# A change to a kernel

A Trainium2 kernel in raw Bass for eight cores. Each change is traced through the code before it is run; then its result is given, and at the end why.

## The inputs

From the reference program:

~~~python
D_MODEL = 1024
BATCH = 16
SEQ = 2048
DEPTH = 1
HEAD_DIM = 64
HEADS_PER_GROUP = 8
DILATED_GROUPS = ((128, 1), (512, 4), (2048, 16))
N_ATTN_HEADS = HEADS_PER_GROUP * len(DILATED_GROUPS)
ATTN_QKV_WIDTH = N_ATTN_HEADS * HEAD_DIM
ATTN_OUT_WIDTH = HEADS_PER_GROUP * HEAD_DIM
N_FOURIER_GROUPS = 4
FOURIER_GROUP_DIM = 128
FOURIER_WIDTH = N_FOURIER_GROUPS * FOURIER_GROUP_DIM
D_FF = 4 * D_MODEL
NUM_BUCKETS = 32
REL_MAX_DISTANCE = 1024
Q_OFF = 0
K_OFF = Q_OFF + ATTN_QKV_WIDTH
V_OFF = K_OFF + ATTN_QKV_WIDTH
F_OFF = V_OFF + ATTN_QKV_WIDTH
GA_OFF = F_OFF + FOURIER_WIDTH
GF_OFF = GA_OFF + D_MODEL
IN_WIDTH = GF_OFF + D_MODEL
DEEPNORM_ALPHA = (2 * DEPTH) ** 0.25
DEEPNORM_BETA = (8 * DEPTH) ** -0.25
LN_EPS = 1e-5
NEG_INF = -1e30
def setup_inputs(seed: int = 0) -> dict:
    key = jax.random.key(seed)
    ks = jax.random.split(key, 16)
    f32 = jnp.float32
    nrm = lambda k, shape, scale: jax.random.normal(k, shape, f32) * scale
    return {
        "x": nrm(ks[0], (BATCH, SEQ, D_MODEL), 1.0),
        "rel_bias": nrm(ks[1], (NUM_BUCKETS, N_ATTN_HEADS), 0.1),
        "w_in": nrm(ks[2], (DEPTH, D_MODEL, IN_WIDTH), D_MODEL ** -0.5),
        "w_fourier_out": nrm(ks[3], (DEPTH, FOURIER_WIDTH, D_MODEL), DEEPNORM_BETA * FOURIER_WIDTH ** -0.5),
        "w_attn_out": nrm(ks[4], (DEPTH, ATTN_OUT_WIDTH, D_MODEL), DEEPNORM_BETA * ATTN_OUT_WIDTH ** -0.5),
        "w_out": nrm(ks[5], (DEPTH, D_MODEL, D_MODEL), DEEPNORM_BETA * D_MODEL ** -0.5),
        "ln1_g": 1.0 + nrm(ks[6], (DEPTH, D_MODEL), 0.02),
        "ln1_b": nrm(ks[7], (DEPTH, D_MODEL), 0.02),
        "w_up": nrm(ks[8], (DEPTH, D_MODEL, D_FF), D_MODEL ** -0.5),
        "b_up": nrm(ks[9], (DEPTH, D_FF), 0.02),
        "w_down": nrm(ks[10], (DEPTH, D_FF, D_MODEL), DEEPNORM_BETA * D_FF ** -0.5),
        "b_down": nrm(ks[11], (DEPTH, D_MODEL), 0.02),
        "ln2_g": 1.0 + nrm(ks[12], (DEPTH, D_MODEL), 0.02),
        "ln2_b": nrm(ks[13], (DEPTH, D_MODEL), 0.02),
    }
~~~

## The kernel

This version passes the check below. Parts that the changes do not touch are left out, as marked.

~~~python
import numpy as np
import ml_dtypes
import concourse.bass as bass
import concourse.mybir as mybir
from concourse.bass_utils import run_bass_kernel_spmd
F32 = mybir.dt.float32
BF16 = mybir.dt.bfloat16
AF = mybir.ActivationFunctionType
ALU = mybir.AluOpType
NCORES = 8
S = 2048
H = S // 2
# ... lines 13 to 22 left out
class Ev:
    def __init__(self, nc, name, table):
        self.sem = nc.alloc_semaphore(name)
        self.count = 0
        self.table = table.setdefault(name, {})
    def tick(self, key, by=1):
        self.count += by
        self.table[key] = self.count
        return by
    def at(self, key):
        return self.table.get(key, 1)
# ... lines 34 to 63 left out
    while pos < q0 + w:
        t = (pos + lead) // 256
        end = min(q0 + w, 256 * (t + 1) - lead)
        out.append((t, pos + lead - 256 * t, pos, end - pos))
        pos = end
    return out
def tiles_of(d, step):
    if d == 16:
        return (2 * step, 2 * step + 1)
    return (7, 8) if step == 7 else (step,)
WFC_AT = {(k, i): 4 * m + i // 2 for m, k in enumerate((3, 4, 6, 7)) for i in range(1, 8, 2)}
def dense_step(k, i):
    if k == 11:
        return ([("a1024",)] if i == 0 else []) + [("ab", i, 0), ("ab", i, 1)]
    extra = [("wfc", WFC_AT[k, i] // 2, WFC_AT[k, i] % 2)] if (k, i) in WFC_AT else []
    out = [("v", k + 1, c) for c in (2 * i, 2 * i + 1)] if k < 2 else []
    per = 2 if PAIRS[k][1] == 2 else 1
    for n in range(i * per, (i + 1) * per):
        kk, m = (k + 1, n + 2) if n < 6 else (k + 2, n - 6)
        if kk < 12:
            out.append(("proj", kk, m // 4, m % 4))
    return out + extra
def steps_of(k):
    return 4 if PAIRS[k][1] == 2 else 8
# ... lines 88 to 100 stand in the diff
        return nc.dram_tensor(name, list(shape), dt, kind="ExternalInput").ap()
    x_d = din("x", [NSEQ, S, D])
    wqk_d = din("wqk", [12, 2, 128, 8, 128])
    wv_d = din("wv", [3, 128, 8, 512])
    wft_d = din("wft", [128, 4, D])
    wg_d = din("wg", [16, 128, 8, 128])
    wao_d = din("wao", [128, 4, D])
    wfo_d = din("wfo", [128, 4, D])
    wout_d = din("wout", [128, 8, D])
    wup_d = din("wup", [8, 128, 8, 512])
    wdn_d = din("wdn", [8, 128, 8, 512])
    tab_d = din("tab", [128, TABC])
    dft_d = din("dft", [2, 2, 128, 8, 512], BF16)
    c1024_d = din("c1024", [1, S], BF16)
    alt_d = din("alt", [128, 2], BF16)
    ccsc_d = din("ccsc", [128, 130], BF16)
    identb_d = din("identb", [128, 128], BF16)
    identf_d = din("identf", [128, 128])
    pvec_d = din("pvec", [128, 72])
    g2b_d = din("g2b", [128, D])
    b2b_d = din("b2b", [128, D])
    row1_d = din("row1", [8, 3, 128])
    out_d = nc.dram_tensor("out", [NSEQ, S, D], F32, kind="ExternalOutput").ap()
    wout_s = nc.dram_tensor("wout_s", [128, 8 * D], BF16).ap()
# ... lines 125 to 131 left out
    def at(name, off, dtype, shape, parts=128):
        n = 1
        for v in shape:
            n *= v
        t = nc.alloc_sbuf_tensor_at(name, [parts, n], dtype, offset=SBUF0 + off)
        ap = t[:, :]
        if len(shape) == 1:
            return ap
        ax = ["a%d" % i for i in range(len(shape))]
        pat = "p (%s) -> p %s" % (" ".join(ax), " ".join(ax))
        return ap.rearrange(pat, **{ax[i]: shape[i] for i in range(1, len(shape))})
# ... lines 143 to 153 left out
    HERE, THERE = (17856, 180064), (180064, 17856)
# ... lines 155 to 157 left out
    rbc = [[at("rbc%d%d" % (s, i), THERE[s] + (20480, 24576, 8192, 12288)[i], F32, [H], parts=64) for i in range(4)]
# ... lines 159 to 167 left out
    attnT = at("attnT", 50624, BF16, [4, S])
# ... lines 169 to 179 left out
    acc = [at("acc0", 159936, F32, [2, S], parts=65), at("acc1", 67008, F32, [2, S], parts=65)]
# ... lines 181 to 199 left out
    def ev(name):
        return Ev(nc, name, table)
    cst_in = [ev("cst_in%d" % i) for i in range(6)]
    xs_in = [ev("xs_in%d" % i) for i in range(8)]
    tab_out, tab_back = ev("tab_out"), ev("tab_back")
    identb_in = ev("identb_in")
    wv_in = [ev("wv_in%d" % i) for i in range(2)]
    wqk_in = [ev("wqk_in%d" % i) for i in range(2)]
    tab_in, wft_in, wao_in, wfo_in, c1024_in, wout_in = (
        ev(n) for n in ("tab_in", "wft_in", "wao_in", "wfo_in", "c1024_in", "wout_in"))
    dft_in = [ev("dft_in%d" % i) for i in range(4)]
    wg_in = [ev("wg_in%d" % i) for i in range(2)]
    wup_in = [ev("wup_in%d" % i) for i in range(2)]
    wdn_in = [ev("wdn_in%d" % i) for i in range(5)]
    row_in = [ev("row_in%d" % i) for i in range(NROW)]
    g1a_in, c1_in, row1_in, row_out = ev("g1a_in"), ev("c1_in"), ev("row1_in"), ev("row_out")
    wout_cast = ev("wout_cast")
    wup_cast = [ev("wup_cast%d" % i) for i in range(8)]
    wdn_cast = [ev("wdn_cast%d" % i) for i in range(8)]
    den_out, den_in, rden_out, nyq_in = (ev(n) for n in ("den_out", "den_in", "rden_out", "nyq_in"))
    rden_in = [ev("rden_in%d" % i) for i in range(4)]
    out_done = [ev("out_done%d" % i) for i in range(NROW)]
    xtr, wfc_mm, v_mm, proj_mm, score, pv = (ev(n) for n in ("xtr", "wfc_mm", "v_mm", "proj_mm", "score", "pv"))
    f_mm, gate_mm, y_mm, mix_mm, h_tr, up_mm, down_mm = (
        ev(n) for n in ("f_mm", "gate_mm", "y_mm", "mix_mm", "h_tr", "up_mm", "down_mm"))
    a_x, a_wfc, a_v, a_proj, a_tab, a_exp, a_four, a_gate, a_norm, a_h, a_sq, a_o = (
        ev(n) for n in ("a_x", "a_wfc", "a_v", "a_proj", "a_tab", "a_exp", "a_four", "a_gate", "a_norm", "a_h",
                        "a_sq", "a_o"))
# ... lines 228 to 234 stand in the diff
    LAST_PV = (11, 7, 0)
    MSL = ((0, 128), (128, 256), (256, 260))
    def cs512(tq):
        return slice(tq * 512, (tq + 1) * 512)
    def on_act(key):
        return key[-1] % 2 == 0
    def tensor_program(pe):
        hold = [None] * 8
        turn = [0]
        def take(key, until, b=None):
            if b is None:
                b = turn[0] % 8
                turn[0] += 1
            if hold[b] is not None:
                pe.wait_ge(hold[b][0].sem, hold[b][0].at(hold[b][1]))
            hold[b] = until
            place[key] = b
            return bank[b]
        def x_tile(s, tt, b=None):
            i = tt % NXS[s]
            pe.wait_ge(xs_in[i].sem, xs_in[i].at((s, tt)))
            if s > 0 and tt == 0:
                pe.wait_ge(identb_in.sem, identb_in.at(s))
# ... lines 258 to 279 left out
        def proj_tile(s, k, which, tq, b=None):
# ... lines 281 to 284 left out
            for dc in range(8):
                ins = pe.matmul(bk[:, :], wqk[:, k % 2, which, dc, :], xT[s][:, dc, cs512(tq)],
# ... lines 287 to 322 left out
        def attention(s):
            sturn, oturn, dturn = [0], [0], [0]
            obank = {}
            def scores(k, i):
# ... lines 327 to 332 left out
                for e2 in range(2):
                    key = (s, k, i, e2)
                    bks.append(take(("score",) + key, (a_exp, key), sturn[0] % 4))
                    sturn[0] += 1
                for n, (c, q0, w, _, bcol) in enumerate(vs):
                    for e2 in range(2):
                        r = slice(64 * e2, 64 * e2 + 64)
                        ins = pe.matmul(bks[e2][:, bcol:bcol + w], qk[s][r, k % 2, 1, c * 128:(c + 1) * 128],
                                        qk[s][r, k % 2, 0, q0:q0 + w], start=n == 0, stop=False, skip_group_check=True)
                        if n == len(vs) - 1:
                            ins.then_inc(score.sem, score.tick((s, k, i, e2)))
            def values(k, i, par):
# ... lines 345 to 352 left out
                for part in range(2 if d == 16 else 1):
                    for e2 in range(2):
                        if part == 0:
                            pe.wait_ge(d_mul.sem, d_mul.at((s, k, i, e2)))
                        for (c, q0, w, _, bcol) in (vs[2 * part:2 * part + 2] if d == 16 else vs):
                            for t, col, pos, n in pieces_of(d, q0, w):
                                first = (k, t) not in obank
                                if first:
                                    obank[k, t] = take(("o", s, k, t), (d_acc, (s, k, t)), 4 + oturn[0] % 2)
                                    oturn[0] += 1
                                ins = pe.matmul(obank[k, t][0:65, 256 * e2 + col:256 * e2 + col + n],
                                                V[:, g, c, 2 * pp + e2, :],
                                                PT[s][:, par, e2, bcol + pos - q0:bcol + pos - q0 + n],
# ... lines 366 to 378 left out
        def fourier(s):
            pe.wait_ge(a_four.sem, a_four.at((s, "ab", 7, 1)))
            pe.wait_ge(c1024_in.sem, c1024_in.at(s))
            for kt in range(2):
                k0 = kt * 512
                pb = []
                for m in range(3):
                    key = (s, "p", kt, m)
                    pb.append(take(key, (a_four, (s, "nyq", kt) if m == 2 else (s, "psb", kt, m))))
                pe.wait_ge(dft_in[2 * kt].sem, dft_in[2 * kt].at(s))
                for c in range(8):
                    for m, (a, z) in enumerate(MSL):
                        pe.matmul(pb[m][0:z - a, :], AB[:, c, a:z], dftb[s][2 * kt][:, c, :], start=c == 0, stop=False)
                for m, (a, z) in enumerate(MSL):
                    ins = pe.matmul(pb[m][0:z - a, :], a1024[0:1, a:z], c1024[0:1, k0:k0 + 512], start=False, stop=True)
                    ins.then_inc(f_mm.sem, f_mm.tick((s, "p", kt, m)))
                qb = [take((s, "q", kt, m), (d_reft, (s, kt, m))) for m in range(2)]
                pe.wait_ge(dft_in[2 * kt + 1].sem, dft_in[2 * kt + 1].at(s))
                for c in range(8):
                    for m in range(2):
                        ins = pe.matmul(qb[m][:, :], AB[:, c, 260 + 128 * m:388 + 128 * m], dftb[s][2 * kt + 1][:, c, :],
                                        start=c == 0, stop=c == 7)
                        if c == 7:
                            ins.then_inc(f_mm.sem, f_mm.tick((s, "q", kt, m)))
            key = (s, "n")
            bk = take(key, (a_four, key))
            pe.wait_ge(cst_in[3].sem, cst_in[3].at(0))
            for c in range(9):
                for m, (a, z) in enumerate(MSL):
                    if c < 8:
                        pe.matmul(bk[0:z - a, m:m + 1], AB[:, c, a:z], alt[:, 0:1], start=c == 0 and m == 0,
                                  stop=False, skip_group_check=True)
                    else:
                        ins = pe.matmul(bk[0:z - a, m:m + 1], a1024[0:1, a:z], c1024[0:1, H:H + 1], start=False,
                                        stop=True, skip_group_check=True)
            ins.then_inc(f_mm.sem, f_mm.tick(key))
# ... lines 415 to 420 stand in the diff
                for tq in range(4):
                    for af in range(2):
                        key = (s, dc, tq, af)
                        bk = take(("gate",) + key, (a_gate, key))
                        for kc in range(8):
                            ins = pe.matmul(bk[:, :], wg[:, 2 * (dc % 2) + af, kc, :], xT[s][:, kc, cs512(tq)],
                                            start=kc == 0, stop=kc == 7)
                        ins.then_inc(gate_mm.sem, gate_mm.tick(key))
                    if dc == 0 and tq == 0:
                        pe.wait_ge(d_reft.sem, d_reft.at((s, 1, 1)))
                        pe.wait_ge(a_four.sem, a_four.at((s, "n")))
                        pe.wait_ge(nyq_in.sem, nyq_in.at(s))
                    for af, (w, y) in enumerate(((wao, attnT), (wfo, reft))):
                        key = (s, dc, tq, af)
                        bk = take(("y",) + key, (d_y, key))
                        for j in range(4):
                            ins = pe.matmul(bk[:, :], w[:, j, dc * 128:(dc + 1) * 128], y[:, j, cs512(tq)],
                                            start=j == 0, stop=j == 3)
                        ins.then_inc(y_mm.sem, y_mm.tick(key))
                    if dc == 7 and tq in (1, 2):
                        if tq == 1:
                            pe.wait_ge(wout_in.sem, wout_in.at(s))
                            pe.wait_ge(d_y.sem, d_y.at((s, 7, 0, "m")))
                        mix(s, 2 * tq - 2)
# ... lines 445 to 547 left out
    def scalar_program(act):
# ... lines 549 to 609 left out
                cosines_out(AB[:, c, 0:260], bank[place[key]][:, 0:260], key)
            else:
                copy(AB[:, c, 260:516], bank[place[key]][:, 0:256], a_four, key)
        def exps(s, n):
            k, i = STEPS[n]
            vs = [v for v in VIS[GROUPS[PAIRS[k][1]][1]] if v[3] == i]
            c0, c1 = min(v[4] for v in vs), max(v[4] + v[2] for v in vs)
            if n >= 2:
                kp, ip = STEPS[n - 2]
                act.wait_ge(pv.sem, pv.at((s, kp, ip, 1 if PAIRS[kp][1] == 2 else 0)))
            for e2 in range(2):
                key = (s, k, i, e2)
                act.wait_ge(score.sem, score.at(key))
                act.activation(out=PT[s][:, n % 2, e2, c0:c1], in_=bank[place[("score",) + key]][:, c0:c1],
                               func=AF.Exp).then_inc(a_exp.sem, a_exp.tick(key))
        def attention(s):
            exps(s, 0)
            for n, (k, i) in enumerate(STEPS):
                if n + 1 < len(STEPS):
                    exps(s, n + 1)
                for t in dense_step(k, i):
                    dict(v=v_out, proj=proj_out, wfc=wfc_out, a1024=a1024_out, ab=ab_out)[t[0]](s, *t[1:])
        def fourier(s):
            for kt in range(2):
# ... lines 634 to 639 stand in the diff
                for m in range(2):
                    copy(psb[:, 2 * kt + m, :], bank[place[s, "p", kt, m]][:, :], a_four, (s, "psb", kt, m))
            act.wait_ge(f_mm.sem, f_mm.at((s, "n")))
            act.wait_ge(d_attn.sem, d_attn.at((s, 3, 7)))
            bk = bank[place[s, "n"]]
            act.activation(out=nyq[s][:, H:H + 1], in_=bk[0:4, 2:3], func=AF.Copy)
            for ch in range(3):
                act.activation(out=reft[:, ch, H:H + 1], in_=bk[:, ch % 2:ch % 2 + 1], func=AF.Copy)
            copy(reft[:, 3, H:H + 1], bk[:, 1:2], a_four, (s, "n"))
        def merge(s):
            for dc in range(8):
                for tq in range(4):
                    n = dc * 4 + tq
                    for af in range(2):
                        key = (s, dc, tq, af)
                        act.wait_ge(gate_mm.sem, gate_mm.at(key))
                        if n >= 2:
                            act.wait_ge(d_y.sem, d_y.at((s, (n - 2) // 4, (n - 2) % 4, af)))
                        act.activation(out=gts[:, n % 2, af, :], in_=bank[place[("gate",) + key]][:, :],
                                       func=AF.Sigmoid).then_inc(a_gate.sem, a_gate.tick(key))
                    if dc == 7 and tq > 0:
                        for sub in ((0,), (1, 2), (3,))[tq - 1]:
                            norm(s, sub)
        def norm(s, tt):
# ... lines 664 to 710 left out
    def vector_program(dve):
# ... lines 712 to 717 left out
        def load_stage(s):
# ... lines 719 to 732 left out
            for which in range(2):
                for tq in (1, 3):
                    key = (s, 0, which, tq)
                    dve.wait_ge(proj_mm.sem, proj_mm.at(key))
                    src = bank[place[("proj",) + key]][:, :]
                    dst = qk[s][:, 0, which, tq * 512:(tq + 1) * 512]
                    if which == 0:
                        dve.tensor_scalar(out=dst, in0=src, scalar1=0.125, scalar2=None,
                                          op0=ALU.mult).then_inc(d_proj.sem, d_proj.tick(key))
                    else:
                        dve.tensor_copy(out=dst, in_=src).then_inc(d_proj.sem, d_proj.tick(key))
        def v_out(s, g, c):
            key = (s, g, c)
            dve.wait_ge(v_mm.sem, v_mm.at(key))
            dve.tensor_copy(out=V[:, g, c, :, 0:64],
                            in_=bank[place[("v",) + key]][:, :].rearrange("p (h e) -> p h e", h=8)
                            ).then_inc(d_v.sem, d_v.tick(key))
        def add_out(s, k, t):
            pp, g = PAIRS[k]
            d = GROUPS[g][1]
            L = S // d
            src = bank[place["o", s, k, t]][0:65, :].rearrange("p (e q) -> p e q", e=2)
            a = acc[pp % 2]
            if d == 16:
                dve.wait_ge(pv.sem, pv.at((s, k, t // 2, t % 2)))
            else:
# ... lines 759 to 765 stand in the diff
                dve.wait_ge(d_acc.sem, d_acc.at((s, k - 1, last_tile(k - 1))))
            def put(av, sv):
                if first:
                    return dve.tensor_copy(out=av, in_=sv)
                return dve.tensor_tensor(out=av, in0=sv, in1=av, op=ALU.add)
            if d == 16:
                av = a.rearrange("p e (n r) -> p e r n", r=16)[:, :, 2 * t:2 * t + 2, :]
                ins = put(av, src.rearrange("p e (r n) -> p e r n", r=2))
            else:
                pos, hi = max(0, 256 * t - 64), min(S, 256 * t + 192)
                while pos < hi:
                    end = min(hi, (pos // L + 1) * L)
                    col = pos + 64 - 256 * t
                    sv = src[:, :, col:col + end - pos]
                    if d == 1:
                        ins = put(a[:, :, pos:end], sv)
                    else:
                        r, l0 = pos // L, pos % L
                        ins = put(a.rearrange("p e (l r) -> p e r l", r=d)[:, :, r, l0:l0 + end - pos], sv)
                    pos = end
            ins.then_inc(d_acc.sem, d_acc.tick((s, k, t)))
# ... lines 787 to 803 stand in the diff
            d = GROUPS[g][1]
            vs = [v for v in VIS[d] if v[3] == i]
            c0, c1 = min(v[4] for v in vs), max(v[4] + v[2] for v in vs)
            for e2 in range(2):
                hg = 2 * pp + e2
                if d == 16:
                    p = PT[s][:, n % 2, e2, :].rearrange("p (a b) -> p a b", a=4)
                    t = tab[:, 8192 + 128 * hg:8192 + 128 * hg + 128].unsqueeze(1).to_broadcast([128, 4, 128])
                else:
                    p = PT[s][:, n % 2, e2, c0:c1]
                    t = tab[:, 512 * (8 * g + hg) + c0:512 * (8 * g + hg) + c1]
                key = (s, k, i, e2)
                dve.wait_ge(a_exp.sem, a_exp.at(key))
                dve.tensor_tensor(out=p, in0=p, in1=t, op=ALU.mult).then_inc(d_mul.sem, d_mul.tick(key))
        def attention(s):
            if s == 0:
                dve.wait_ge(a_tab.sem, a_tab.at(s))
            else:
                dve.wait_ge(tab_back.sem, tab_back.at(s))
            muls(s, 0)
            for n, (k, i) in enumerate(STEPS):
                pp, g = PAIRS[k]
                if n + 1 < len(STEPS):
# ... lines 827 to 834 stand in the diff
                    fold(s, i + 3)
                for t in tiles_of(GROUPS[g][1], i):
                    add_out(s, k, t)
        def fold(s, c):
            lo = 1 if c == 0 else 0
            x0 = xT[s][:, :, 128 * c + lo:128 * c + 128]
            x1 = xT[s][:, :, S - 128 * c - lo:S - 128 * c - 128:-1]
            if c == 0:
                dve.wait_ge(pv.sem, pv.at((s, 9, 7, 0)))
            if c >= 3:
                dve.wait_ge(f_mm.sem, f_mm.at((s, "ab", c - 3, 1)))
            dve.tensor_tensor(out=xeo[:, c % 3, 0, :, lo:128], in0=x0, in1=x1, op=ALU.add)
            if c == 0:
                dve.tensor_copy(out=xeo[:, 0, 0, :, 0:1], in_=xT[s][:, :, 0:1])
                dve.memset(xeo[:, 0, 1, :, 0:1], 0.0)
            dve.tensor_tensor(out=xeo[:, c % 3, 1, :, lo:128], in0=x0, in1=x1,
                              op=ALU.subtract).then_inc(d_fold.sem, d_fold.tick((s, c)))
        def fourier(s):
            for kt in range(2):
                k0 = kt * 512
                lo = 1 if kt == 0 else 0
                mir = slice(S - k0 - lo, S - k0 - 512, -1)
                for m in range(2):
                    dve.wait_ge(a_four.sem, a_four.at((s, "psb", kt, m)))
                    dve.wait_ge(f_mm.sem, f_mm.at((s, "q", kt, m)))
                    a, b = psb[:, 2 * kt + m, :], bank[place[s, "q", kt, m]]
                    for ch, front, back in ((m, ALU.add, ALU.subtract), (2 + m, ALU.subtract, ALU.add)):
                        dve.tensor_tensor(out=reft[:, ch, k0:k0 + 512], in0=a, in1=b[:, :], op=front)
                        ins = dve.tensor_tensor(out=reft[:, ch, mir], in0=a[:, lo:512], in1=b[:, lo:512], op=back)
                    ins.then_inc(d_reft.sem, d_reft.tick((s, kt, m)))
# ... lines 865 to 871 stand in the diff
                    n = (dc * 4 + tq) % 2
                    for af in range(2):
                        key = (s, dc, tq, af)
                        dve.wait_ge(y_mm.sem, y_mm.at(key))
                        dve.wait_ge(a_gate.sem, a_gate.at(key))
                        dve.tensor_tensor(out=t12[:, n, af, :], in0=bank[place[("y",) + key]][:, :],
                                          in1=gts[:, n, af, :], op=ALU.mult).then_inc(d_y.sem, d_y.tick(key))
                    dve.wait_ge(d_y.sem, d_y.at((s, dc, tq, 1)))
                    dve.tensor_tensor(out=mergedT[s][:, dc, cs512(tq)], in0=t12[:, n, 0, :], in1=t12[:, n, 1, :],
                                      op=ALU.add).then_inc(d_y.sem, d_y.tick((s, dc, tq, "m")))
                    if dc == 7 and tq in (1, 2):
                        mix(s, 2 * tq - 2)
                        mix(s, 2 * tq - 1)
        def stats(s, ln, tt, sb, halves):
            for half in range(2):
                dve.bn_stats(out=sb[:, half * 6:half * 6 + 6], in_=halves[half]).then_inc(
                    d_st.sem, d_st.tick((s, ln, tt, half)))
            dve.wait_ge(d_st.sem, d_st.at((s, ln, tt, 1)))
            dve.bn_aggr(out=sb[:, 12:14], in_=sb[:, 0:12].rearrange("p (a b) -> p a b", a=2)).then_inc(
                d_st.sem, d_st.tick((s, ln, tt, "a")))
            dve.wait_ge(d_st.sem, d_st.at((s, ln, tt, "a")))
            dve.tensor_scalar(out=sb[:, 13:14], in0=sb[:, 13:14], scalar1=EPS, scalar2=None,
                              op0=ALU.add).then_inc(d_st.sem, d_st.tick((s, ln, tt, "v")))
            dve.wait_ge(p_pow.sem, p_pow.at((s, ln, tt)))
            dve.scalar_tensor_tensor(out=sb[:, 15:16], in0=sb[:, 12:13], scalar=-1.0, in1=sb[:, 14:15], op0=ALU.mult,
                                     op1=ALU.mult).then_inc(d_st.sem, d_st.tick((s, ln, tt, "n")))
        def mix(s, tt):
            r = tt % NROW
            dve.wait_ge(row_in[r].sem, row_in[r].at((s, tt)))
            for half in range(2):
# ... lines 902 to 904 left out
                dve.scalar_tensor_tensor(out=row[s][r][:, hs], in0=row[s][r][:, hs], scalar=ALPHA,
                                         in1=bank[place[("mix",) + key]][:, :], op0=ALU.mult,
# ... lines 907 to 911 left out
        def h_out(s, tt):
# ... lines 913 to 915 left out
            for j in range(4):
                dc = 4 + j
                ins = dve.tensor_scalar(out=h1T[:, dc, sub * 128:(sub + 1) * 128], in0=bk[:, j * 128:(j + 1) * 128],
                                        scalar1=pvec[:, G1 + dc:G1 + dc + 1], scalar2=pvec[:, B1 + dc:B1 + dc + 1],
                                        op0=ALU.mult, op1=ALU.add)
            ins.then_inc(d_h.sem, d_h.tick((s, tt)))
        def residual(s, tq, half, sub):
# ... lines 923 to 925 left out
            dve.wait_ge(p_ah.sem, p_ah.at((s, 4 * tq + sub)))
            dve.tensor_tensor(out=z, in0=bank[place[("down",) + key]][:, :], in1=z,
                              op=ALU.add).then_inc(d_res.sem, d_res.tick(key))
        def o_out(s, tt):
# ... lines 930 to 938 left out
            dve.scalar_tensor_tensor(out=z, in0=z, scalar=sb[:, 12:13], in1=g2b[:, 0:512], op0=ALU.subtract,
                                     op1=ALU.mult).then_inc(d_o.sem, d_o.tick((s, tt, "z0")))
            dve.wait_ge(d_o.sem, d_o.at((s, tt, "z0")))
            dve.scalar_tensor_tensor(out=z, in0=z, scalar=sb[:, 14:15], in1=b2b[:, 0:512], op0=ALU.mult,
# ... lines 943 to 974 left out
        dve.tensor_scalar(out=row1[:, 0:2, :], in0=row1[:, 0:2, :], scalar1=ALPHA, scalar2=None,
                          op0=ALU.mult).then_inc(d_set.sem, d_set.tick("g1a"))
# ... lines 977 to 983 left out
            merge(s)
            mlp(s)
    def gpsimd_program(pool):
        casts = [(wup_s[i], wup_d[i].rearrange("p c n -> p (c n)"), wup_cast[i]) for i in range(8)]
        casts.insert(2, (wout_s, wout_d.rearrange("p c n -> p (c n)"), wout_cast))
        casts += [(wdn_s[i], wdn_d[i].rearrange("p c n -> p (c n)"), wdn_cast[i]) for i in range(8)]
        def cast_weight():
            if casts:
                o, i, e = casts.pop(0)
                pool.dma_start(out=o, in_=i).then_inc(e.sem, e.tick(0, 16))
        def load_x(s, tt):
            i = tt % NXS[s]
            if tt >= NXS[s]:
                pool.wait_ge(xtr.sem, xtr.at((s, tt - NXS[s])))
            e = xs_in[i]
            pool.dma_start(out=xs[s][:, i, :], in_=x_d[s, tt * 128:(tt + 1) * 128, :]).then_inc(
                e.sem, e.tick((s, tt), 16))
        def load_wqk(s, k):
            if k >= 2:
                pool.wait_ge(proj_mm.sem, proj_mm.at((s, k - 2, 1, 3)))
            pool.dma_start(out=wqk[:, k % 2], in_=wqk_d[4 * PAIRS[k][1] + PAIRS[k][0]].rearrange("a p c n -> p a c n")
                           ).then_inc(wqk_in[k % 2].sem, wqk_in[k % 2].tick((s, k), 16))
        def load_wv(s, g):
# ... lines 1007 to 1012 stand in the diff
            if dc >= 2:
                pool.wait_ge(gate_mm.sem, gate_mm.at((s, dc - 2, 3, 1)))
            b = 2 * (dc % 2)
            pool.dma_start(out=wg[:, b:b + 2], in_=wg_d.rearrange("(a c) p k n -> c p a k n", a=2)[dc]
                           ).then_inc(wg_in[dc % 2].sem, wg_in[dc % 2].tick((s, dc), 16))
        def power(s, ln, tt, sb):
            pool.wait_ge(d_st.sem, d_st.at((s, ln, tt, "v")))
            pool.tensor_tensor(out=sb[:, 14:15], in0=sb[:, 13:14], in1=mhalf[:, 0:1],
                               op=ALU.pow).then_inc(p_pow.sem, p_pow.tick((s, ln, tt)))
        def residual(s, tt):
            r = row[s][tt % NROW]
            if tt == 0:
                pool.wait_ge(g1a_in.sem, g1a_in.at(s))
                pool.wait_ge(c1_in.sem, c1_in.at(s))
            pool.wait_ge(h_tr.sem, h_tr.at((s, tt, 1)))
            pool.tensor_tensor(out=r, in0=r, in1=g1a, op=ALU.mult).then_inc(p_ah.sem, p_ah.tick((s, tt, "g")))
            pool.wait_ge(p_ah.sem, p_ah.at((s, tt, "g")))
            pool.tensor_tensor(out=r, in0=r, in1=c1, op=ALU.add).then_inc(p_ah.sem, p_ah.tick((s, tt)))
        def o_out(s, tt):
            power(s, 2, tt, st2[:, tt % 4])
            z = row[s][tt % NROW][:, 512:1024]
            if s == 0 and tt == 0:
                pool.wait_ge(cst_in[5].sem, cst_in[5].at(0))
            pool.wait_ge(a_o.sem, a_o.at((s, tt)))
            pool.tensor_tensor(out=z, in0=z, in1=g2b[:, 512:1024], op=ALU.mult).then_inc(
                p_o.sem, p_o.tick((s, tt, "g")))
            pool.wait_ge(p_o.sem, p_o.at((s, tt, "g")))
            pool.tensor_tensor(out=z, in0=z, in1=b2b[:, 512:1024], op=ALU.add).then_inc(p_o.sem, p_o.tick((s, tt)))
        pool.wait_ge(d_set.sem, d_set.at("mhalf"))
        for s in range(NSEQ):
            if s == 0:
                for tt in range(16):
                    load_x(s, tt)
                    if tt == 2:
                        load_wv(s, 0)
                    if tt == 10:
                        load_wqk(s, 0)
                    if tt == 13:
                        pool.dma_start(out=tabc, in_=tab_d).then_inc(tab_in.sem, tab_in.tick(s, 16))
                load_wqk(s, 1)
                pool.wait_ge(xtr.sem, xtr.at((s, 15)))
                load_wv(s, 1)
                pool.wait_ge(d_set.sem, d_set.at("c1"))
# ... lines 1056 to 1068 stand in the diff
            load_wg(s, 0)
            pool.wait_ge(d_mul.sem, d_mul.at((s, 11, 7, 1)))
            pool.dma_start(out=wao[:, 3:4], in_=wao_d[:, 3:4]).then_inc(wao_in.sem, wao_in.tick((s, 1), 16))
            pool.wait_ge(rden_in[3].sem, rden_in[3].at((s, 3, 3)))
            for dc in range(8):
                if dc < 7:
                    load_wg(s, dc + 1)
                cast_weight()
            cast_weight()
            cast_weight()
            for sub in range(4):
                power(s, 1, sub, st[:, sub])
            for sub in range(4):
                residual(s, sub)
            for tq in range(4):
                if s + 1 < NSEQ and tq == 3:
                    pool.wait_ge(mix_mm.sem, mix_mm.at((s, 15, 1)))
                    load_wv(s + 1, 0)
                    pool.wait_ge(p_ah.sem, p_ah.at((s, 15)))
                    for tt in range(4):
                        load_x(s + 1, tt)
                    pool.wait_ge(up_mm.sem, up_mm.at((s, 3, 31)))
                    for tt in range(4, 11):
                        load_x(s + 1, tt)
# ... lines 1093 to 1106 left out
    def sync_program(sp):
# ... lines 1108 to 1127 left out
                tq, c = (n - 5) // 8, (n - 5) % 8
                last = c % 4 == 3
                sp.wait_ge(down_mm.sem, down_mm.at((s, tq, c // 4, 3) if last else (s, n - 5, "chunk")))
            sp.dma_start(out=wdn[s][n % 5].rearrange("p c n -> p (c n)"), in_=wdn_s[n % 8]).then_inc(
                wdn_in[n % 5].sem, wdn_in[n % 5].tick((s, n), 16))
        def store(s, tt):
            r = tt % NROW
            sp.wait_ge(d_o.sem, d_o.at((s, tt, "z1")))
            sp.wait_ge(p_o.sem, p_o.at((s, tt)))
            sp.dma_start(out=out_d[s, tt * 128:(tt + 1) * 128, :], in_=row[s][r]).then_inc(
                out_done[r].sem, out_done[r].tick((s, tt), 16))
        def denominators(s, pp):
            a = acc[pp % 2]
            sp.wait_ge(d_acc.sem, d_acc.at((s, 3 * pp + 2, last_tile(3 * pp + 2))))
            sp.dma_start(out=den_s, in_=a[64:65, :, :].rearrange("o e t -> o (e t)")).then_inc(
                den_out.sem, den_out.tick((s, pp), 16))
            sp.wait_ge(den_out.sem, den_out.at((s, pp)))
            sp.dma_start(out=rd, in_=den_s.rearrange("o (p j) -> (o p) j", j=32)).then_inc(
                den_in.sem, den_in.tick((s, pp), 16))
        def rdenominators(s, pp):
            sp.wait_ge(d_rec.sem, d_rec.at((s, pp)))
            sp.dma_start(out=rden_s.rearrange("o (p j) -> (o p) j", j=32), in_=rd).then_inc(
                rden_out.sem, rden_out.tick((s, pp), 16))
            sp.wait_ge(rden_out.sem, rden_out.at((s, pp)))
# ... lines 1152 to 1160 stand in the diff
            load_wup(s, 1)
            sp.wait_ge(y_mm.sem, y_mm.at((s, 7, 3, 1)))
            sp.wait_ge(d_y.sem, d_y.at((s, 7, 3, "m")))
            for n, (o, e) in enumerate(((g1a, g1a_in), (c1, c1_in))):
                sp.dma_start(out=o, in_=row_s[:, n * D:(n + 1) * D].to_broadcast([128, D])).then_inc(
                    e.sem, e.tick(s, 16))
            for tt in range(4, NROW):
                load_row(s, tt)
            if s + 1 < NSEQ:
                sp.dma_start(out=identb[s + 1], in_=identb_d).then_inc(identb_in.sem, identb_in.tick(s + 1, 16))
            for tq in range(4):
                for fg in range(8):
                    n = tq * 8 + fg
                    if tq > 0 and fg >= 4 and tq < 3:
                        load_row(s, 4 * tq + fg)
                    if fg % 2 == 1:
                        load_wdn(s, 8 * tq + fg // 2 + 1)
                    elif tq == 0 and fg == 0:
                        load_wdn(s, 0)
                    if n + 2 < 32:
                        load_wup(s, n + 2)
                load_wdn(s, 8 * tq + 5)
                load_wdn(s, 8 * tq + 6)
                load_wdn(s, 8 * tq + 7)
# ... lines 1185 to 1191 left out
                sp.dma_start(out=tab, in_=tab_s).then_inc(tab_back.sem, tab_back.tick(s + 1, 16))
        for i, (o, d) in enumerate(((identb[0], identb_d), (identf, identf_d), (ccsc, ccsc_d), (alt, alt_d), (pvec, pvec_d))):
            if o is not None:
                e = cst_in[i]
                sp.dma_start(out=o, in_=d).then_inc(e.sem, e.tick(0, 16))
        for s in range(NSEQ):
            if s == 0:
                sp.dma_start(out=row1, in_=row1_d).then_inc(row1_in.sem, row1_in.tick(0, 16))
                sp.wait_ge(d_set.sem, d_set.at("c1"))
                for n in range(2):
                    sp.dma_start(out=row_s[:, n * D:(n + 1) * D].rearrange("o (c p) -> (o c) p", p=128),
                                 in_=row1[:, n, :]).then_inc(row_out.sem, row_out.tick(n, 16))
                sp.wait_ge(xtr.sem, xtr.at((s, 15)))
                for o, d in ((g2b, g2b_d), (b2b, b2b_d)):
                    sp.dma_start(out=o, in_=d).then_inc(cst_in[5].sem, cst_in[5].tick(0, 16))
                sp.wait_ge(a_tab.sem, a_tab.at((s, 0)))
                sp.wait_ge(a_tab.sem, a_tab.at(s))
                sp.dma_start(out=tab_s, in_=tab).then_inc(tab_out.sem, tab_out.tick(0, 16))
                sp.wait_ge(row_out.sem, row_out.at(1))
            for pp in range(3):
                denominators(s, pp)
                rdenominators(s, pp)
            sp.wait_ge(pv.sem, pv.at((s, 10, 3, 1)))
            sp.wait_ge(proj_mm.sem, proj_mm.at((s, 11, 1, 3)))
# ... lines 1216 to 1222 stand in the diff
            for m in range(2):
                sp.wait_ge(d_reft.sem, d_reft.at((s, 1, m)))
            sp.wait_ge(a_four.sem, a_four.at((s, "n")))
            for m in range(2):
                sp.dma_start(out=reft[0:128:64, 2 + m, :], in_=nyq[s][2 * m:2 * m + 2, :]).then_inc(
                    nyq_in.sem, nyq_in.tick(s, 16))
            sp.wait_ge(d_attn.sem, d_attn.at((s, 3, 7)))
            if s == 0:
                sp.wait_ge(wout_cast.sem, wout_cast.at(0))
            sp.dma_start(out=wout.rearrange("p c n -> p (c n)"), in_=wout_s).then_inc(
                wout_in.sem, wout_in.tick(s, 16))
            sp.wait_ge(f_mm.sem, f_mm.at((s, "n")))
            sp.wait_ge(nyq_in.sem, nyq_in.at(s))
            for tt in range(4):
                load_row(s, tt)
            load_wup(s, 0)
            mlp(s)
        for i in range(NROW):
            sp.wait_ge(out_done[i].sem, out_done[i].at((NSEQ - 1, NROW + i)))
    with nc.Block() as block:
        @block.tensor
        def _(pe):
            tensor_program(pe)
# ... lines 1246 to 1262 left out
def host_inputs(x, rel_bias, w_in, w_fourier_out, w_attn_out, w_out, ln1_g, ln1_b, w_up, b_up, w_down, b_down,
# ... lines 1264 to 1303 left out
    cs = np.stack([np.cos(ang), np.sin(ang)]) / np.sqrt(S)
    c1024 = np.ascontiguousarray(cs[0, S // 2:S // 2 + 1, :]).astype(ml_dtypes.bfloat16)
    dft = cs[:, :S // 2, :S // 2].reshape(2, 8, 128, 2, 512).transpose(3, 0, 2, 1, 4)
    alt = np.repeat(cs[0, :128, S // 2:S // 2 + 1], 2, axis=1).astype(ml_dtypes.bfloat16)
# ... lines 1308 to 1344 left out
~~~

## The check

Each version is built for the chip and then run in the instruction-level simulator with its race detector on. The run must end, and the outputs must be finite and agree with the reference within bounds. A version can fail by a data race, a semaphore race, a deadlock, NaN or inf, wrong values, a read of memory that it has not written, or a refusal by the build. The simulator fills memory that was never written with NaN and refuses most reads of bytes that still belong to an earlier tile. The race detector takes semaphore waits and drains, with what follows from them, as order. Queue order serves between TensorE's matmuls and transposes, except in the row-tile case below; on another engine it does not order a compute instruction's write after an earlier compute instruction's read, whatever the distance. It also counts as data races, when nothing orders them, two engines on one PSUM bank and 32-partition quadrant, reads included; two matmuls from different row tiles of one tiling mode into one bank and quadrant; and two Pool instructions in which different Q7 cores both read or both write the same 16 partitions, the cores being counted from each operand's start partition. A wait on an engine's compute instruction covers its earlier compute instructions. Most reads of SBUF or PSUM bytes last written under another tensor's name are refused, padding included.

## Change 1, to the kernel above

~~~diff
--- before.py
+++ after.py
@@ -88,13 +88,6 @@
 def last_tile(k):
     return 7 if PAIRS[k][1] == 2 else 8
 RECIP_AT = {(3, 5): 0, (6, 5): 1, (9, 5): 2}
-PRODUCTS_AT = {(10, 2): ((2, 0), (2, 1)), (10, 3): ((2, 2), (2, 3)), (11, 0): ((2, 4),), (11, 1): ((2, 5),),
-               (11, 2): ((2, 6),), (11, 3): ((2, 7),)}
-for _pp in range(2):
-    for _n in range(6):
-        PRODUCTS_AT[3 * _pp + 4, 2 + _n] = ((_pp, _n),)
-    for _n in range(2):
-        PRODUCTS_AT[3 * _pp + 5, _n] = ((_pp, 6 + _n),)
 def emit(table):
     nc = bass.Bass("TRN2", target_bir_lowering=False)
     def din(name, shape, dt=F32):
@@ -228,7 +221,7 @@
     d_set, d_x, d_v, d_proj, d_mul, d_acc, d_rec, d_attn, d_fold, d_reft, d_y, d_z, d_st, d_h, d_relu, d_res, d_o = (
         ev(n) for n in ("d_set", "d_x", "d_v", "d_proj", "d_mul", "d_acc", "d_rec", "d_attn", "d_fold", "d_reft",
                         "d_y", "d_z", "d_st", "d_h", "d_relu", "d_res", "d_o"))
-    p_pow, p_ah, p_o = ev("p_pow"), ev("p_ah"), ev("p_o")
+    p_pow, p_ah, p_o, p_attn = ev("p_pow"), ev("p_ah"), ev("p_o"), ev("p_attn")
     place = {}
     VIS = {d: visits_of(d) for _, d in GROUPS}
     STEPS = [(k, i) for k in range(12) for i in range(steps_of(k))]
@@ -415,6 +408,7 @@
         def merge(s):
             pe.wait_ge(wao_in.sem, wao_in.at((s, 1)))
             pe.wait_ge(wfo_in.sem, wfo_in.at(s))
+            pe.wait_ge(p_attn.sem, p_attn.at((s, 2, 7)))
             pe.wait_ge(d_attn.sem, d_attn.at((s, 3, 7)))
             for dc in range(8):
                 pe.wait_ge(wg_in[dc % 2].sem, wg_in[dc % 2].at((s, dc)))
@@ -634,6 +628,8 @@
                 k0 = kt * 512
                 lo = 1 if kt == 0 else 0
                 bk = bank[place[s, "p", kt, 2]]
+                if kt == 0:
+                    act.wait_ge(p_attn.sem, p_attn.at((s, 2, 7)))
                 act.wait_ge(f_mm.sem, f_mm.at((s, "p", kt, 2)))
                 act.activation(out=nyq[s][:, k0:k0 + 512], in_=bk[0:4, :], func=AF.Copy)
                 copy(nyq[s][:, S - k0 - lo:S - k0 - 512:-1], bk[0:4, lo:512], a_four, (s, "nyq", kt))
@@ -759,7 +755,7 @@
                 dve.wait_ge(pv.sem, pv.at((s, k, min(t, 7), 0)))
             first = k % 3 == 0
             if t == 0 and first and pp >= 2:
-                dve.wait_ge(d_attn.sem, d_attn.at((s, pp - 2, 7)))
+                dve.wait_ge(p_attn.sem, p_attn.at((s, pp - 2, 7)))
             if t == 0 and first and pp == 1:
                 dve.wait_ge(v_mm.sem, v_mm.at((s, 2, 15)))
             if t == 0 and not first:
@@ -787,17 +783,16 @@
         def reciprocals(s, pp):
             dve.wait_ge(den_in.sem, den_in.at((s, pp)))
             dve.reciprocal(out=rd, in_=rd).then_inc(d_rec.sem, d_rec.tick((s, pp)))
-        def product(s, pp, n):
+        def product(s, n):
             e2, q = n // 4, n // 2
             cs = cs512(n % 4)
-            b = q if pp == 3 else q % 2
             if n % 2 == 0:
-                dve.wait_ge(rden_in[b].sem, rden_in[b].at((s, pp, q)))
+                dve.wait_ge(rden_in[q].sem, rden_in[q].at((s, 3, q)))
             if n == 0:
-                dve.wait_ge(d_acc.sem, d_acc.at((s, 3 * pp + 2, last_tile(3 * pp + 2))))
-            dve.tensor_tensor(out=attnT[64 * e2:64 * e2 + 64, pp, cs], in0=acc[pp % 2][0:64, e2, cs],
-                              in1=rbc[s][b][:, 512 * (n % 2):512 * (n % 2) + 512],
-                              op=ALU.mult).then_inc(d_attn.sem, d_attn.tick((s, pp, n)))
+                dve.wait_ge(d_acc.sem, d_acc.at((s, 11, last_tile(11))))
+            dve.tensor_tensor(out=attnT[64 * e2:64 * e2 + 64, 3, cs], in0=acc[1][0:64, e2, cs],
+                              in1=rbc[s][q][:, 512 * (n % 2):512 * (n % 2) + 512],
+                              op=ALU.mult).then_inc(d_attn.sem, d_attn.tick((s, 3, n)))
         def muls(s, n):
             k, i = STEPS[n]
             pp, g = PAIRS[k]
@@ -827,8 +822,6 @@
                     muls(s, n + 1)
                 if (k, i) in RECIP_AT:
                     reciprocals(s, RECIP_AT[k, i])
-                for sums in PRODUCTS_AT.get((k, i), ()):
-                    product(s, *sums)
                 if k == 10 and i > 0:
                     fold(s, i - 1)
                 if k == 11 and i < 5:
@@ -865,7 +858,7 @@
                 if kt == 0:
                     reciprocals(s, 3)
             for n in range(8):
-                product(s, 3, n)
+                product(s, n)
         def merge(s):
             for dc in range(8):
                 for tq in range(4):
@@ -1007,6 +1000,16 @@
             if g == 2:
                 pool.wait_ge(v_mm.sem, v_mm.at((s, 0, 15)))
             pool.dma_start(out=wv[:, g % 2], in_=wv_d[g]).then_inc(wv_in[g % 2].sem, wv_in[g % 2].tick((s, g), 16))
+        def product(s, pp, n):
+            e2, q = n // 4, n // 2
+            cs = cs512(n % 4)
+            if n % 2 == 0:
+                pool.wait_ge(rden_in[q % 2].sem, rden_in[q % 2].at((s, pp, q)))
+            if n == 0:
+                pool.wait_ge(d_acc.sem, d_acc.at((s, 3 * pp + 2, last_tile(3 * pp + 2))))
+            pool.tensor_tensor(out=attnT[64 * e2:64 * e2 + 64, pp, cs], in0=acc[pp % 2][0:64, e2, cs],
+                               in1=rbc[s][q % 2][:, 512 * (n % 2):512 * (n % 2) + 512],
+                               op=ALU.mult).then_inc(p_attn.sem, p_attn.tick((s, pp, n)))
         def load_wg(s, dc):
             if dc == 0:
                 pool.wait_ge(f_mm.sem, f_mm.at((s, "ab", 7, 1)))
@@ -1056,13 +1059,14 @@
                 pool.dma_start(out=wft, in_=wft_d).then_inc(wft_in.sem, wft_in.tick(0, 16))
             for k in range(12):
                 for _ in range((0, 1, 2, 2)[k] if k < 4 else 1 if k in (6, 9) else 0):
-                    if k in (6, 9):
-                        pool.wait_ge(d_attn.sem, d_attn.at((s, k // 3 - 2, 5)))
                     cast_weight()
                 if k == 0:
                     load_wv(s, 2)
                 if k + 2 < 12:
                     load_wqk(s, k + 2)
+                if k in (3, 6, 9):
+                    for n in range(8):
+                        product(s, k // 3 - 1, n)
             pool.wait_ge(d_mul.sem, d_mul.at((s, 10, 3, 1)))
             pool.dma_start(out=wfo, in_=wfo_d).then_inc(wfo_in.sem, wfo_in.tick(s, 16))
             pool.dma_start(out=wao[:, 0:3], in_=wao_d[:, 0:3]).then_inc(wao_in.sem, wao_in.tick((s, 0), 16))
@@ -1152,9 +1156,9 @@
             for q in range(4):
                 b = q if pp == 3 else q % 2
                 if q >= 2 and pp < 3:
-                    sp.wait_ge(d_attn.sem, d_attn.at((s, pp, 2 * q - 3)))
+                    sp.wait_ge(p_attn.sem, p_attn.at((s, pp, 2 * q - 3)))
                 elif q < 2 and pp > 0:
-                    sp.wait_ge(d_attn.sem, d_attn.at((s, pp - 1, 2 * q + 5)))
+                    sp.wait_ge(p_attn.sem, p_attn.at((s, pp - 1, 2 * q + 5)))
                 sp.dma_start(out=rbc[s][b], in_=rden_s[:, q * H:(q + 1) * H].to_broadcast([64, H])).then_inc(
                     rden_in[b].sem, rden_in[b].tick((s, pp, q), 16))
         def mlp(s):
@@ -1216,7 +1220,7 @@
             sp.dma_start(out=c1024, in_=c1024_d).then_inc(c1024_in.sem, c1024_in.tick(s, 16))
             for n in range(3):
                 load_dft(s, n)
-            sp.wait_ge(d_attn.sem, d_attn.at((s, 2, 7)))
+            sp.wait_ge(p_attn.sem, p_attn.at((s, 2, 7)))
             load_dft(s, 3)
             denominators(s, 3)
             rdenominators(s, 3)
~~~

### Trace

1. The hunks in order.
 - `PRODUCTS_AT` is deleted: no step table places the products of pp 0 to 2 on VectorE.
 - A semaphore `p_attn` is added.
 - PE `merge` adds a wait for `p_attn (s,2,7)`.
 - ACT `fourier` adds the same wait at kt 0.
 - `add_out` for pp 2 and 3 waits on `p_attn (s,pp-2,7)` instead of `d_attn`.
 - DVE `product` is reduced to pp 3: `attnT[.., 3, ..]`, `acc[1]`, `rbc[s][q]`.
 - The calls in DVE `attention` and `fourier` follow.
 - Pool gains `product(s, pp, n)`: reads `acc[pp % 2]` and `rbc[s][q % 2]`, writes `attnT[.., pp, ..]`.
 - The Pool loop loses a wait before the casts at k 6 and 9, and runs eight products after `load_wqk` at k 3, 6, 9.
 - Sync `rdenominators` and the `load_dft(s, 3)` wait move to `p_attn`.

2. `p_attn` values. Pool ticks once per product, so for s=0 `(0,0,0)` is 1, `(0,0,7)` is 8, `(0,1,7)` is 16, `(0,2,7)` is 24. One engine increments it. Every printed `p_attn` key has pp 0 to 2: `rdenominators(3)` asks only q 0 and 1, keys `(2,5)` and `(2,7)`. `d_attn` is still ticked for pp 3, and each printed remaining wait has key `(s,3,7)`. A key never ticked would give `self.table.get(key, 1)`; no printed line asks for one. One more semaphore matters little: the printed list stays below the 256 on the core, of which some are reserved.

3. Legality of `pool.tensor_tensor(out=attnT[64 * e2:...], in0=acc[..][0:64..], in1=rbc..)`. All three are SBUF, so the ban on PSUM for Pool is not met. Both inputs start at partition 0 over 64 partitions; the output starts at 0 or 64. Each access has 512 elements per partition. The arithmetic is the old multiply, fp32 in, bf16 out. Pool already runs `tensor_tensor` with mult.

4. Do different Q7 cores clash? Counted from the operand starts, cores 0 to 3 read partitions 0 to 63 of `acc` and `rbc` in all products, and write 0 to 63 for n 0 to 3, 64 to 127 for n 4 to 7. Among products no byte is touched by two cores. `residual` and `o_out` span 128 partitions, so core 4 writes partition 64 there. For these the chain is `p_attn (2,7)` to PE `merge`, then `h_tr`, which Pool waits for. For s=1 the first product follows `rden_in`, issued by sync after its stores waited on `p_o`. That closes it for `residual` and `o_out`.

5. Is there a deadlock? First trip: Pool at k 3 issues `load_wqk(s, 5)` after `proj_mm (s,3,1,3)`, produced during k 2. Product `(0,0)` waits `rden_in[0]`: sync needs `d_rec (s,0)`, given by DVE at step (3,5), then broadcasts q 0 and q 1. q 2 needs `p_attn (0,1)` = 2, q 3 needs `(0,3)` = 4; products 0,1 need q 0, products 2,3 need q 1. So Pool and sync alternate without a cycle.
 Does holding Pool starve PE? `load_wqk(s, 6)` comes after the products. Projection 6 first appears in dense steps of k 4 (n 6, 7), after step (3,5). Middle: at k 6 `load_wqk(s, 8)` precedes the products, and weight 9 is first used late in k 7, after (6,5). Last: at k 9 `load_wqk(s, 11)` precedes them; no projection weight remains to load. DVE at (6,0) needs `p_attn (0,7)` and at (9,0) `(1,7)`, which need only DVE work up to (3,5) and (6,5). No cycle.

6. `rden_in[b]` counts. Buffer 0 takes q 0, then q 2 only after `p_attn (pp,1)`, whose producer waited for q 0. For pp 1, q 0 follows `(0,5)`, after products 4 and 5 read q 2. Buffer 1 is alike with `(pp,3)` and `(pp-1,7)`. For pp 3, `(2,5)` and `(2,7)` do the same. One DMA at a time is in flight on each semaphore, and no buffer is rewritten before its readers finish.

7. Reuse of `acc`. Pool reads `acc0` for pp 0 after `d_acc` of k 2; DVE overwrites it at (6,0) after `p_attn (0,7)`. That wait also covers row 64, read by the `den_out` DMA, because Pool waited `rden_in`, after sync waited `den_out`. `acc1` repeats this at (9,0).

8. Reuse of DRAM `rden_s`. `rdenominators(1)` rewrites it while broadcast q 3 of pp 0 might still read it. The former order came through DVE products. Now sync waits `d_rec (s,1)`, given at (6,5), and DVE had waited `p_attn (0,7)` at (6,0); Pool's products 6 and 7 follow `rden_in` of q 3. pp 2 uses (9,0) before (9,5). pp 3 has sync's own wait for `(2,7)`. Closed.

9. Is writing `attnT[..,0,..]` now too early? It was written from step (4,2), now after (3,5). Through `d_rec` Pool inherits DVE's waits up to there, including `v_mm (s,2,15)` taken at (3,0). Which tensor held 50624 to 67008 before stands in left-out lines. The printed work between (3,5) and (4,2), and between (6,5) and (7,2), retires no visible buffer, since projection weights and `wft` stay in use past both.

10. Which later writers relied on pp 2 products being on DVE before `fold`? `reft` by DVE follows `a_four` of `psb`, which ACT issues after its new wait; `nyq` and `psb` also follow it. `dftb[3]` waits `(2,7)` on sync. The first three DFT loads follow `p_attn (2,3)` from `rdenominators(2)`, the strength they had. `wfo` and `wao[0:3]` wait only `d_mul (10,3,1)`, which DVE ticks ahead of the old products, so they were never ordered behind those.

11. `load_wg(s, 0)` is the delicate one. It waits `f_mm (s,"ab",7,1)`, which formerly followed the last pp 2 product through `fold` 7, at (11,4). Now that link is gone, and Pool's queue does not order the DMA's write after a product's read. Does `wg` share bytes with `rbc` or `acc0`? `rbc[s]` lies in the half that swaps with s, while `wg` has no s index, so a share with `rbc` is unlikely. `wg` must live beside `reft` and `attnT` in merge, and `acc0` is the size of `reft`. The address of `wg` is left out, so this stays open but with no printed sign of overlap. `load_wg(s, 1)` follows `rden_in[3] (3,3)`, hence sync's `(2,7)` wait.

12. The dropped `d_attn` wait before casts at k 6 and 9 guarded only DRAM-to-DRAM copies into scratch of their own; it was pacing. PE `merge` reads all of `attnT` after `p_attn (2,7)` and `d_attn (3,7)`.

13. Weighing. Every moved read or write has a wait, direct or transitive, and no cycle appears. The riskiest printed access is Pool's read of `acc0` against the rewrite for pp 2, closed by `dve.wait_ge(p_attn.sem, p_attn.at((s, pp - 2, 7)))`. The residual doubt is an unseen overlap with `wg` or an unseen former tenant of `attnT`, either a data race. The forecast is that the version passes.

Verdict before the run: it passes the check (chance of passing: 80 in 100).

### Result

The version passed the check. It also gave the right result on a Trainium2 chip.

## Why change 1 passed

A near version failed with a data race:

~~~text
RaceCondition: Single-core race (core 0)
WRITE(psb_126) without proper synchronization with prior op READ(acc0_117) which is Pool instruction #65, but this WRITE is only synchronized with Pool instructions through #64.
Prior Instruction I-20644 :  PL TensorTensor out=[dt.bfloat16@attnT_105_set+528384:[[8192, 64], [1, 512]]] in=[dt.float32@acc0_117_set+2048:[[4096, 64], [1, 512]], dt.float32@rbc00_59_set:[[1024, 64], [1, 512]]] op=AluOpType.mult  update:S[p_attn]++1
Current Instruction I-14776 : ACT Activation out=[dt.float32@psb_126_set+1536:[[2048, 128], [1, 512]]] in=[dt.float32@bank0_set:[[512, 128], [1, 512]], 0, 1, 0] func=ActivationFunctionType.Copy  update:S[a_four]++1
~~~

From that version to this one:

~~~diff
--- before.py
+++ after.py
@@ -629,4 +629,6 @@
                 lo = 1 if kt == 0 else 0
                 bk = bank[place[s, "p", kt, 2]]
+                if kt == 0:
+                    act.wait_ge(p_attn.sem, p_attn.at((s, 2, 7)))
                 act.wait_ge(f_mm.sem, f_mm.at((s, "p", kt, 2)))
                 act.activation(out=nyq[s][:, k0:k0 + 512], in_=bk[0:4, :], func=AF.Copy)
~~~

Broken most easily: ACT `fourier` writing `psb` while Pool still reads `acc0`. The message shows the two names sharing bytes; `psb`'s address is not printed. With products on DVE, (2,7) ran at step (11,3), before fold 7 at (11,4), whose matmul ACT's waits followed. Moving them to Pool cut that link.

Decoded, the Pool read is product (2,4): `attnT` starts at 64 × 8192 + 4096, so slice 2 on partitions 64 up, and `acc0_117` at element 2048 is e2 = 1, first 512 columns. The ACT write starts at element 1536, so `psb[:, 3, :]`, kt 1, m 1. ACT was ordered only through Pool #64. That is (2,3), which sync waits for in `rdenominators(s, 2)` before issuing `load_dft(s, 2)`; `dft_in[2]` and `f_mm` carry it to ACT.

The added lines, `if kt == 0:` and `act.wait_ge(p_attn.sem, p_attn.at((s, 2, 7)))`, wait for count 24 at s = 0, so all pp 2 reads precede `nyq` and `psb`, and DVE's `reft`, which waits for `psb`.

The deciding rule, from the check's text and the message, is that a write needs a wait covering each earlier read on another engine. The near version was not run on a chip.

The trace in hindsight. The verdict was reached, but the decisive pair was never named. Step 10 came nearest, with "nyq and psb also follow it", and so closed it without saying that `psb` lies over `acc0`. It also noted the (2,3) strength of the DFT loads, which is exactly the message's limit of #64. Step 13 ranked the `acc0` rewrite for pp 2 as riskiest instead. 

Step 9 (former tenant of `attnT`) and step 11 (address of `wg`, and the size of `reft`) rested on left-out lines or a guess. The run settles both doubts for the detector: neither gave a race. The clean chip result does not prove the order.

To carry over. When reads move to another engine's queue, list every later tenant of the buffers read, and check that each writer's waits reach the last moved read, not only an earlier one that other loads happen to pass on.
